# A change to a kernel

A Trainium2 kernel in Tile. Each change is traced through the code before it is run; then its result is given, and at the end why.

## The inputs

From the reference program:

~~~python
D_MODEL = 1024
BATCH = 1
SEQ = 1024
DEPTH = 1
HEAD_DIM = 64
ROPE_THETA = 10000.0
EPS = 1e-6
ATTN_SCALE = HEAD_DIM ** -0.5
Q_BLOCK = 128
DSA_HEADS = 8
DSA_Q_RANK = 256
DSA_KV_RANK = 128
IDX_HEADS = 8
IDX_DIM = 64
IDX_SCALE = IDX_HEADS ** -0.5 * IDX_DIM ** -0.5
DSA_TOPK_MAX = 256
NSA_HEADS = 8
NSA_KV_HEADS = 2
NSA_GROUP = NSA_HEADS // NSA_KV_HEADS
CMP_BLOCK = 32
CMP_STRIDE = 16
SLC_BLOCK = 64
SLC_COUNT = 16
WINDOW = 512
FORCE_BONUS = 1e4
MIX_WIDTH = DSA_HEADS * HEAD_DIM + NSA_HEADS * HEAD_DIM
IN_SIZES = (DSA_Q_RANK, DSA_KV_RANK, IDX_DIM, IDX_HEADS,
            NSA_HEADS * HEAD_DIM, 3 * 2 * NSA_KV_HEADS * HEAD_DIM, NSA_HEADS * 3)
IN_WIDTH = sum(IN_SIZES)
MEM_LEN = 256
XATTN_HEADS = 4
XATTN_HEAD_DIM = 128
D_FF = 4 * D_MODEL
kernel_name = "hybrid_dsa_nsa_memory_block"
~~~

The reference program's inputs, by name, type and shape:

~~~text
x: float32 [1, 1024, 1024]
mem: float32 [1, 256, 1024]
norm1_g: float32 [1, 1024]
w_in: float32 [1, 1024, 1760]
dsa_cq_g: float32 [1, 256]
dsa_ckv_g: float32 [1, 128]
w_dsa_uq: float32 [1, 256, 512]
w_dsa_ukv: float32 [1, 128, 128]
w_idx_q: float32 [1, 256, 512]
idx_k_ln_g: float32 [1, 64]
idx_k_ln_b: float32 [1, 64]
dsa_qn_g: float32 [1, 64]
dsa_kn_g: float32 [1, 64]
nsa_cmp_pe: float32 [1, 2, 32, 64]
w_nsa_cmp: float32 [1, 2, 32, 64, 64]
nsa_qn_g: float32 [1, 64]
nsa_kn_g: float32 [1, 3, 64]
w_out: float32 [1, 1024, 1024]
norm2_g: float32 [1, 1024]
mem_norm_g: float32 [1, 1024]
w_xq: float32 [1, 1024, 512]
w_xk: float32 [1, 1024, 512]
w_xv: float32 [1, 1024, 512]
xq_norm_g: float32 [1, 128]
xk_norm_g: float32 [1, 128]
w_xo: float32 [1, 512, 1024]
norm3_g: float32 [1, 1024]
w_ff_in: float32 [1, 1024, 4096]
w_ff_out: float32 [1, 4096, 1024]
~~~

## The kernel

This version passes the check below. Parts that the changes do not touch are left out, as marked.

~~~python
import math
from contextlib import ExitStack
import numpy as np
import concourse.bass as bass
import concourse.tile as tile
from concourse import mybir
F32 = mybir.dt.float32
F32R = mybir.dt.float32r
BF16 = mybir.dt.bfloat16
U32 = mybir.dt.uint32
I32 = mybir.dt.int32
I16 = mybir.dt.int16
U16 = mybir.dt.uint16
AF = mybir.ActivationFunctionType
ALU = mybir.AluOpType
AX = mybir.AxisListType
PSUM = bass.MemoryType.PSUM
DRAM = bass.MemoryType.DRAM
P = 128
L = 1024
DM = 1024
NT = L // P
BLOCKS = ((0, 2), (2, 3), (5, 3))
EPS = 1e-6
NEG = -1e30
TOPK = 256
IDX_SCALE = 8 ** -0.5 * 64 ** -0.5
XSCALE = 128 ** -0.5
NCMP = 63
KG = 2
NS = 8
RINGS = {
    "p1": {"x4": 4, "relu": 2, "wraw": 3, "whi": 5, "wlo": 4, "c8": 2, "c4": 2, "kraw": 8, "pc": 2},
    "dn": {"x4": 2, "b4": 3, "h": 8, "relu": 2, "wraw": 2, "whi": 4, "wlo": 4},
    "d2": {"x4": 2, "b4": 3, "h": 8, "relu": 2, "wraw": 3, "whi": 6, "wlo": 6},
}
PSUMS = {"p1": {"D": 4, "M": 4}, "main": {"S": 2, "PT": 2, "PV": 1, "D": 2, "M": 1}}
TAGS = {"p1": ("D", "M"), "dn": ("D", "M"), "d2": ("S", "PT")}
PLAN_HEAD = ("ag", "av")
PLAN_MAIN = ("ag",)
PLAN_TAIL = ("ag", "av", "ag")
SLC, WIN, DSA, IDX = 0, 2, 4, 5
_INS = ["x", "mem", "norm1_g", "w_in", "dsa_cq_g", "dsa_ckv_g", "w_dsa_uq", "w_dsa_ukv", "w_idx_q", "idx_k_ln_g",
        "idx_k_ln_b", "dsa_qn_g", "dsa_kn_g", "nsa_cmp_pe", "w_nsa_cmp", "nsa_qn_g", "nsa_kn_g", "w_out", "norm2_g",
        "mem_norm_g", "w_xq", "w_xk", "w_xv", "xq_norm_g", "xk_norm_g", "w_xo", "norm3_g", "w_ff_in", "w_ff_out"]
def shape_constants():
# ... lines 47 to 61 left out
    return {
        "c_ident": np.eye(P, dtype=np.float32),
        "c_cos": np.ascontiguousarray(c2.reshape(NT, P, 64).transpose(1, 0, 2)),
        "c_sin": np.ascontiguousarray(s2.reshape(NT, P, 64).transpose(1, 0, 2)),
        "c_ccos": np.concatenate([c2[end], c2[end]], 0),
        "c_csin": np.concatenate([s2[end], s2[end]], 0),
        "c_causal": causal,
        "c_window": window,
        "c_cmask": np.ascontiguousarray(cm.transpose(1, 0, 2)),
    }
TC_ARGS = {"schedule_with_timeline_sim": True}
T_ATT = (40.0, 170.0, 260.0)
T_MEM, T_DENSE, SPLIT1, HEAD = 25.0, 110.0, 200.0, 80.0
def drain(gen):
    for _ in gen:
        pass
def beside(ga, ta, gb, tb):
    da = db = 0.0
    la = lb = True
    while la or lb:
        if la and (not lb or da * tb <= db * ta):
            w = next(ga, None)
            la = w is not None
            da += w or 0.0
        else:
            w = next(gb, None)
            lb = w is not None
            db += w or 0.0
        if w is not None:
            yield w
def merge(a, b):
    drain(beside(*a, *b))
def chain(*gens):
    for x in gens:
        yield from x
def alternate(*streams):
    streams = list(streams)
    i = 0
    while streams:
        i %= len(streams)
        w = next(streams[i], None)
        if w is None:
            streams.pop(i)
        else:
            i += 1
            yield w
def take(gen, amount):
    done = 0.0
    while done < amount:
        w = next(gen, None)
        if w is None:
            return
        done += w
        yield w
def build(nc, tc, I, C, out):
    v, s, g, te = nc.vector, nc.scalar, nc.gpsimd, nc.tensor
    ctx = ExitStack()
    W = {n: I[n][0] for n in I}
    cst = ctx.enter_context(tc.tile_pool(name="cst", bufs=1))
    dr = ctx.enter_context(tc.tile_pool(name="dr", bufs=1, space=DRAM))
    psum = {"pool": None, "n": None}
    at_pool = tc.tile_pool(name="at", bufs=1, side="right", reuse_waits="tile")
    at = at_pool.__enter__()
    p1_pool, p1_psum = tc.tile_pool(name="p1", bufs=1, reuse_waits="tile"), tc.tile_pool(name="ps1", bufs=1, space=PSUM)
    p1 = p1_pool.__enter__()
    psum.update(pool=p1_psum.__enter__(), n=PSUMS["p1"])
    def pst(tag, shape):
        return psum["pool"].tile(shape, F32, tag=tag, name="ps" + tag, bufs=psum["n"][tag])
    def ring(pool, tag, shape, dt=F32):
        n = RINGS[pool.name if isinstance(pool.name, str) else "dn"][tag]
        return pool.tile(shape, dt, tag=tag, name=tag, bufs=n)
    def row(ap):
        return ap[None, :]
    def const(name, shape, pool=cst):
        t = pool.tile(shape, F32, tag=name, name=name)
        nc.sync.dma_start(t, C[name])
        return t
    def const16(name, shape):
        t = at.tile(shape, BF16, tag=name, name=name)
        f = ring(p1, "x4", shape)
        nc.sync.dma_start(f, C[name])
        v.tensor_copy(t, f)
        return t
    def bcast(name, src, w):
        t = cst.tile([P, w], F32, tag=name, name=name)
        nc.sync.dma_start(t, src.to_broadcast([P, w]))
        return t
    def swap(x):
        return halves(x)[..., ::-1, :]
    def halves(x):
        if len(x.shape) == 2:
            return x.rearrange("p (j i) -> p j i", j=2)
        return x.rearrange("p h (j i) -> p h j i", j=2)
    def mm(o, a, b, start, stop):
        te.matmul(o, a, b, start=start, stop=stop)
    def small(pool, tag, w, dt=F32, bufs=2, p=P):
        return pool.tile([p, w], dt, tag=tag, name=tag, bufs=bufs)
    ident = const("c_ident", [P, P])
    mhalf = cst.tile([P, 1], F32, tag="mhalf", name="mhalf")
    v.memset(mhalf, -0.5)
    def rsqrt_of(pool, ss, n, w, tag):
        ms = small(pool, tag + "ms", w)
        v.tensor_scalar(ms, ss, 1.0 / n, EPS, op0=ALU.mult, op1=ALU.add)
        r = small(pool, tag + "r", w)
        g.tensor_tensor(r, ms, mhalf[:, 0:1].to_broadcast([P, w]), op=ALU.pow)
        return r
    def split_ps(src, hi, lo):
        s.activation(hi, src, AF.Copy)
        v.tensor_tensor(lo, src, hi, op=ALU.subtract)
    plan = {"i": 0, "w": PLAN_MAIN}
    def split_w(raw, hi, lo):
        h, l = plan["w"][plan["i"] % len(plan["w"])]
        plan["i"] += 1
        if h == "a":
            s.activation(hi, raw, AF.Copy)
        elif h == "v":
            v.tensor_copy(hi, raw)
        else:
            g.tensor_scalar(hi, raw, 1.0, 1.0, op0=ALU.mult, op1=ALU.mult)
        (v if l == "v" else g).tensor_tensor(lo, raw, hi, op=ALU.subtract)
    def load_w(pool, shape, *srcs):
        raw = ring(pool, "wraw", shape)
        for dst, src in srcs:
            nc.sync.dma_start(dst(raw), src)
        hi, lo = ring(pool, "whi", shape, F32R), ring(pool, "wlo", shape, F32R)
        split_w(raw, hi, lo)
        return hi, lo
    def to_T(pool, x_t, hi, lo, nk):
        for c in range(0, nk, 4):
            m = min(4, nk - c)
            pt = pst(TAGS[pool.name][1], [P, m, P])
            for j in range(m):
                te.transpose(pt[:, j, :], x_t[:, (c + j) * P:(c + j + 1) * P], ident)
            split_ps(pt, hi[:, c:c + m, :], lo[:, c:c + m, :])
    def norm_T(pool, x_t, gb, hi, lo):
        ss = small(pool, "nss", 1)
        xn = ring(pool, "x4", [P, DM])
        s.activation(xn, x_t, AF.Square, accum_out=ss)
        r = rsqrt_of(pool, ss, DM, 1, "n")
        v.scalar_tensor_tensor(xn, x_t, r[:, 0:1], gb, op0=ALU.mult, op1=ALU.mult)
        to_T(pool, xn, hi, lo, DM // P)
    def gemm(pool, xhi, xlo, nk, nt, wsrc, chunks, consume):
        for ci, parts in enumerate(chunks):
            w = sum(n for _, n in parts)
            gr = []
            for k0 in range(0, nk, KG):
                kn = min(KG, nk - k0)
                srcs, o = [], 0
                for c0, n in parts:
                    srcs.append((lambda r, o=o, n=n: r[:, :, o:o + n],
                                 wsrc[k0 * P:(k0 + kn) * P, c0:c0 + n].rearrange("(k p) n -> p k n", p=P)))
                    o += n
                hi, lo = load_w(pool, [P, kn, w], *srcs)
                gr += [(hi[:, k, :], lo[:, k, :]) for k in range(kn)]
            for t in range(nt):
                pt = pst(TAGS[pool.name][0], [P, w])
                for k in range(nk):
                    wh, wl = gr[k]
                    xh, xl = xhi(t, k), xlo(t, k)
                    mm(pt, xh, wh, k == 0, False)
                    mm(pt, xh, wl, False, False)
                    mm(pt, xl, wh, False, k == nk - 1)
                consume(ci, t, pt)
                yield nk * 3 * w / 2400.0
    def xT(pool, nt):
        xh = pool.tile([P, DM // P, nt * P], F32R, tag="xh", name="xh")
        xl = pool.tile([P, DM // P, nt * P], F32R, tag="xl", name="xl")
        return (xh, xl, lambda t, k: xh[:, k, t * P:(t + 1) * P], lambda t, k: xl[:, k, t * P:(t + 1) * P],
                lambda t: (xh[:, :, t * P:(t + 1) * P], xl[:, :, t * P:(t + 1) * P]))
    def gain(pool, src, tag="x4"):
        gb = ring(pool, tag, [P, DM])
        nc.sync.dma_start(gb, row(src).to_broadcast([P, DM]))
        return gb
    cos = const("c_cos", [P, NT, 64], at)
    sin = const("c_sin", [P, NT, 64], at)
    qg = at.tile([P, 3, 64], F32, tag="qg", name="qg")
    nc.sync.dma_start(qg[:, 0, :], row(W["dsa_qn_g"]).to_broadcast([P, 64]))
    nc.sync.dma_start(qg[:, 1, :], row(W["nsa_qn_g"]).to_broadcast([P, 64]))
    nc.sync.dma_start(qg[:, 2, :], W["nsa_kn_g"][0:1].to_broadcast([P, 64]))
    qgs = at.tile([P, 3, 64], F32, tag="qgs", name="qgs")
    v.tensor_copy(halves(qgs), swap(qg))
    xqg = bcast("xqg", row(W["xq_norm_g"]), 128)
    causal = const16("c_causal", [P, 512])
    window = const16("c_window", [P, 512])
    cmask = const16("c_cmask", [P, NT, 64])
    qraw = [[[dr.tile([P, 4, 256], F32, tag=f"q{k}{t}{c}", name=f"q{k}{t}{c}") for c in range(2)] for t in range(2)]
            for k in range(3)]
    oT_dr = [[dr.tile([P, P], F32, tag=f"o{t}{c}", name=f"o{t}{c}") for c in range(8)] for t in range(NT)]
    KX = [[dr.tile([P, 2, 256], F32R, tag=f"KX{a}{c}", name=f"KX{a}{c}") for c in range(2)] for a in range(2)]
    VX = [[dr.tile([P, 2, 256], F32R, tag=f"VX{a}{c}", name=f"VX{a}{c}") for c in range(2)] for a in range(2)]
    xo_dr = [dr.tile([P, 512], F32, tag=f"xo{t}", name=f"xo{t}") for t in range(NT)]
    def project(pool, pe, st):
        t0, nt = 0, NT
        gb1 = gain(pool, W["norm1_g"])
        xh, xl, xhf, xlf, xt_of = xT(pool, nt)
        for t in range(nt):
            x_t = ring(pool, "x4", [P, DM])
            nc.sync.dma_start(x_t, I["x"][0, (t0 + t) * P:(t0 + t + 1) * P, :])
            norm_T(pool, x_t, gb1, *xt_of(t))
            yield 1.0
        cq = [ring(pool, "c8", [P, nt, 2, P], F32R) for _ in range(2)]
        ckv = [ring(pool, "c4", [P, nt, P], F32R) for _ in range(2)]
        kraw = [ring(pool, "kraw", [P, 6, 64]) for t in range(nt)]
        KT = []
        pc = ring(pool, "pc", [P, 512])
        cqg, ckvg, ctab = pc[:, 0:256], pc[:, 256:384], pc[:, 384:512].rearrange("p (a d) -> p a d", d=64)
# ... lines 268 to 271 left out
        v.tensor_tensor(ctab[:, 0, :], ctab[:, 0, :], qg[:, 2, :], op=ALU.mult)
        v.tensor_tensor(ctab[:, 1, :], ctab[:, 1, :], qgs[:, 2, :], op=ALU.mult)
        kg = ring(pool, "pc", [P, 8, 64])
        lnb = kg[:, 6, :]
        for h, src in enumerate([W["nsa_kn_g"][1:2], W["nsa_kn_g"][1:2], W["nsa_kn_g"][2:3], W["nsa_kn_g"][2:3],
                                 row(W["dsa_kn_g"]), row(W["idx_k_ln_g"]), row(W["idx_k_ln_b"])]):
            nc.sync.dma_start(kg[:, h, :], src.to_broadcast([P, 64]))
        qst = []
        def stage_q(k, c, t, pt):
            if t % 4 == 0:
                qst[:] = [ring(pool, "x4", [P, 4, 256])]
            s.activation(qst[0][:, t % 4, :], pt, AF.Copy)
            if t % 4 == 3:
                nc.sync.dma_start(qraw[k][t // 4][c], qst[0])
        def consume(ci, t, pt):
            T = t0 + t
            if ci in (0, 1):
                w = 256 if ci == 0 else 128
                gn = cqg if ci == 0 else ckvg
                ss = small(pool, "css", 1)
                raw = ring(pool, "relu", [P, 2, 256])
                s.activation(raw[:, 1, :w], pt[:, :w], AF.Square, accum_out=ss)
                s.activation(raw[:, 0, :w], pt[:, :w], AF.Copy)
                r = rsqrt_of(pool, ss, w, 1, "c")
                v.scalar_tensor_tensor(raw[:, 1, :w], raw[:, 0, :w], r[:, 0:1], gn, op0=ALU.mult, op1=ALU.mult)
                dst = [cq[a][:, t, :, :] if ci == 0 else ckv[a][:, t:t + 1, :] for a in range(2)]
                to_T(pool, raw[:, 1, :], dst[0], dst[1], w // P)
            if ci == 1:
                mu = small(pool, "mu", 1)
                v.tensor_reduce(mu, pt[:, 128:192], axis=AX.X, op=ALU.add)
                v.tensor_scalar(mu, mu, -1.0 / 64, None, op0=ALU.mult)
                v.tensor_scalar(kraw[t][:, IDX, :], pt[:, 128:192], mu[:, 0:1], None, op0=ALU.add)
                v.tensor_scalar(st["wi"][:, T, :], pt[:, 192:200], IDX_SCALE, None, op0=ALU.mult)
                s.activation(st["gi"][:, T, :], pt[:, 200:224], AF.Exp, scale=-1.0)
                v.tensor_scalar(st["gi"][:, T, :], st["gi"][:, T, :], 1.0, None, op0=ALU.add)
            if ci in (2, 3):
                stage_q(1, ci - 2, t, pt)
            if ci == 4:
                kd = ring(pool, "relu", [P, 4, 2, 64])
                s.activation(kd, pt.rearrange("p (a d) -> p a d", d=64)[:, :, None, :].to_broadcast([P, 4, 2, 64]), AF.Copy)
                p2 = pst("M", [P, 4, P])
                for a in range(4):
                    te.transpose(p2[:, a, :], kd[:, a, :, :].rearrange("p b d -> p (b d)"), ident)
                for kv in range(2):
                    dst = KT[kv][:, :, t * P:(t + 1) * P]
                    src = p2[:, kv * 2:kv * 2 + 2, :]
                    s.activation(dst, src, AF.Copy)
                    v.tensor_tensor(dst[64:128], src[64:128], dst[64:128], op=ALU.subtract)
            if ci in (5, 6):
                b = ci - 5
                V = st["V"][b]
                s.activation(kraw[t][:, 2 * b:2 * b + 2, :], pt[:, :128].rearrange("p (a d) -> p a d", d=64), AF.Copy)
                split_ps(pt[:, 128:256].rearrange("p (a d) -> p a d", d=64), V[:, T, :, 0, :], V[:, T, :, 1, :])
        def w_in(chunks, first):
            return gemm(pool, xhf, xlf, DM // P, nt, W["w_in"], chunks,
                        lambda ci, t, pt: consume(ci + first, t, pt))
        yield from w_in([[(0, 256)], [(256, 200), (1736, 24)]], 0)
        yield from w_in([[(1224, 256)], [(1480, 256)]], 5)
        for k, name in ((0, "w_dsa_uq"), (2, "w_idx_q")):
            yield from gemm(pool, lambda t, k: cq[0][:, t, k, :], lambda t, k: cq[1][:, t, k, :], 2, nt,
                            W[name], [[(0, 256)], [(256, 256)]],
                            lambda ci, t, pt, k=k: stage_q(k, ci, t, pt))
        def consume_kv(ci, t, pt):
            s.activation(kraw[t][:, DSA, :], pt[:, :64], AF.Copy)
            split_ps(pt[:, 64:128], st["Vd"][:, t0 + t, 0, :], st["Vd"][:, t0 + t, 1, :])
        yield from gemm(pool, lambda t, k: ckv[0][:, t, :], lambda t, k: ckv[1][:, t, :], 1, nt,
                        W["w_dsa_ukv"], [[(0, 128)]], consume_kv)
        def k_prep():
            for t in range(nt):
                T = t0 + t
                kr = kraw[t]
                ta = ring(pool, "relu", [P, 6, 64])
                s.activation(ta, kr, AF.Square)
                ss = small(pool, "kss", 6)
                v.tensor_reduce(ss, ta, axis=AX.X, op=ALU.add)
                r = rsqrt_of(pool, ss, 64, 6, "k")
                v.tensor_tensor(kr, kr, r[:, :, None].to_broadcast([P, 6, 64]), op=ALU.mult)
                g.tensor_tensor(kr, kr, kg[:, 0:6, :], op=ALU.mult)
                g.tensor_tensor(kr[:, IDX, :], kr[:, IDX, :], lnb, op=ALU.add)
                tb = ring(pool, "relu", [P, 6, 64])
                g.tensor_tensor(ta, kr, cos[:, T, None, :].to_broadcast([P, 6, 64]), op=ALU.mult)
                v.tensor_tensor(halves(tb), swap(kr), halves(sin[:, T, :])[:, None, :, :].to_broadcast([P, 6, 2, 32]),
                                op=ALU.mult)
                kd = ring(pool, "x4", [P, 6, 2, 64])
                v.tensor_tensor(kd, ta[:, :, None, :].to_broadcast([P, 6, 2, 64]),
                                tb[:, :, None, :].to_broadcast([P, 6, 2, 64]), op=ALU.add)
                for h0, hn in ((0, 4), (4, 2)):
                    p2 = pst("M", [P, hn, P])
                    for h in range(hn):
                        te.transpose(p2[:, h, :], kd[:, h0 + h, :, :].rearrange("p b d -> p (b d)"), ident)
                    dst = st["K"][:, h0:h0 + hn, T * P:(T + 1) * P]
                    s.activation(dst, p2, AF.Copy)
                    v.tensor_tensor(dst[64:128], p2[64:128], dst[64:128], op=ALU.subtract)
                yield 1.0
        yield from alternate(w_in([[(456, 256)], [(712, 256)]], 2), k_prep())
        KT += [ring(pool, "c8", [P, 2, nt * P], F32R) for _ in range(2)]
        yield from w_in([[(968, 256)]], 4)
        yield from compress(pool, KT, pe, st, ctab)
    def compress(pool, KT, pe, st, ctab):
        nm = NT * 8
        wc = W["w_nsa_cmp"].rearrange("k l d e -> k d l e")
        for kv in range(2):
            cp = pst("D", [P, 2, nm])
            pp = pst("D", [P, 2])
            raws = []
            for j in range(2):
                raw = ring(pool, "x4", [P, 16, 64])
                for dup in range(2):
                    nc.sync.dma_start(raw[dup * 64:dup * 64 + 64], wc[kv][:, j * 16:j * 16 + 16, :])
                raws.append(raw)
            for rr in range(4):
                hi, lo = ring(pool, "whi", [P, 4, P], F32R), ring(pool, "wlo", [P, 4, P], F32R)
                for j in range(2):
                    js = slice(j * 64, j * 64 + 64)
                    split_w(raws[j][:, rr * 4:rr * 4 + 4, :], hi[:, :, js], lo[:, :, js])
                for r in range(4):
                    l = rr * 4 + r
                    for a, w in enumerate((hi, lo)):
                        mm(cp, w[:, r, :], KT[kv][:, :, l::16], l == 0 and a == 0, l == 15 and a == 1)
                    for a, w in enumerate((hi, lo)):
                        mm(pp, w[:, r, :], pe[:, kv, l::16], l == 0 and a == 0, l == 15 and a == 1)
                yield 1.0
            cb = small(pool, "cb", 2, p=64)
            s.activation(cb[:, 0:1], pp[64:128, 1:2], AF.Copy)
            v.tensor_tensor(cb[:, 1:2], pp[0:64, 0:1], cb[:, 0:1], op=ALU.add)
            cT = small(pool, "cT", P, p=64).rearrange("p (a n) -> p a n", a=2)
            s.activation(cT, cp[0:64], AF.Identity, bias=cb[:, 1:2])
            c1 = ring(pool, "relu", [P, 2, nm])[0:64]
            s.activation(c1, cp[64:128], AF.Copy)
            v.tensor_tensor(cT[:, :, 0:nm - 1], cT[:, :, 0:nm - 1], c1[:, :, 1:nm], op=ALU.add)
            p2 = pst("M", [P, P])
            if kv == 0:
                te.transpose(p2[:, 0:64], cT.rearrange("p a n -> p (a n)"), ident[0:64, 0:64])
                ta = ring(pool, "relu", [P, 6, 64])
                ss = small(pool, "kcss", 1)
                s.activation(ta[:, 0, :], p2[:, 0:64], AF.Copy)
                s.activation(ta[:, 1, :], p2[:, 0:64], AF.Square, accum_out=ss)
                r = rsqrt_of(pool, ss, 64, 1, "kc")
                v.tensor_tensor(ta[:, 1, :], ta[:, 0, :], ctab[:, 0, :], op=ALU.mult)
                v.tensor_tensor(halves(ta[:, 2, :]), swap(ta[:, 0, :]), halves(ctab[:, 1, :]), op=ALU.mult)
                v.tensor_tensor(ta[:, 1, :], ta[:, 1, :], ta[:, 2, :], op=ALU.add)
                kcd = ta[:, 4:6, :]
                v.tensor_scalar(kcd, ta[:, 1:2, :].to_broadcast([P, 2, 64]), r[:, 0:1], None, op0=ALU.mult)
                p3 = pst("M", [P, 2, 64])
                te.transpose(p3.rearrange("p a n -> p (a n)"), kcd.rearrange("p a n -> p (a n)"), ident)
                Kc = st["Kc"]
                s.activation(Kc, p3, AF.Copy)
                v.tensor_tensor(Kc[64:128], p3[64:128], Kc[64:128], op=ALU.subtract)
            else:
                Vc = st["Vc"]
                for gg in range(2):
                    te.transpose(p2[0:64, gg * 64:(gg + 1) * 64], cT[:, gg, :], ident[0:64, 0:64])
                split_ps(p2[0:64, :].rearrange("p (a d) -> p a d", a=2), Vc[:, :, 0, :], Vc[:, :, 1, :])
            yield 1.0
    def q_prep(aw, t, kind, hg):
        q = small(aw, "qin", 256).rearrange("p (h d) -> p h d", d=64)
        nc.sync.dma_start(q, qraw[kind][t // 4][hg][:, t % 4, :].rearrange("p (h d) -> p h d", d=64))
        ta = small(aw, "qta", 256, bufs=1).rearrange("p (h d) -> p h d", d=64)
        tb = small(aw, "qtb", 256, bufs=1).rearrange("p (h d) -> p h d", d=64)
        scl = None
        if kind == 2:
            A, B = cos[:, t, :], sin[:, t, :]
        else:
            tab = small(aw, "qtab", 128).rearrange("p (a d) -> p a d", d=64)
            g.tensor_tensor(tab[:, 0, :], cos[:, t, :], qg[:, kind, :], op=ALU.mult)
            g.tensor_tensor(tab[:, 1, :], sin[:, t, :], qgs[:, kind, :], op=ALU.mult)
            A, B = tab[:, 0, :], tab[:, 1, :]
            s.activation(ta, q, AF.Square)
            ss = small(aw, "qss", 4)
            v.tensor_reduce(ss, ta, axis=AX.X, op=ALU.add)
            r = rsqrt_of(aw, ss, 64, 4, "q")
            scl = small(aw, "qscl", 8, bufs=3).rearrange("p (a h) -> p a h", a=2)
            v.tensor_scalar(scl[:, 0, :], r, 0.125, None, op0=ALU.mult)
            v.tensor_scalar(scl[:, 1, :], r, -0.125, None, op0=ALU.mult)
        g.tensor_tensor(ta, q, A[:, None, :].to_broadcast([P, 4, 64]), op=ALU.mult)
        v.tensor_tensor(halves(tb), swap(q), halves(B)[:, None, :, :].to_broadcast([P, 4, 2, 32]), op=ALU.mult)
        qd = small(aw, "qd", 512, bufs=1).rearrange("p (h b d) -> p h b d", h=4, b=2)
        v.tensor_tensor(qd, ta[:, :, None, :].to_broadcast([P, 4, 2, 64]),
                        tb[:, :, None, :].to_broadcast([P, 4, 2, 64]), op=ALU.add)
        own = ("iqh", "iql", 1) if kind == 2 else ("qh", "ql", 2)
        qh = aw.tile([P, 4, P], F32R, tag=own[0], name=own[0], bufs=own[2])
        ql = aw.tile([P, 4, P], F32R, tag=own[1], name=own[1], bufs=own[2])
        p2 = pst("PT", [P, 4, P])
        for h in range(4):
            te.transpose(p2[:, h, :], qd[:, h, :, :].rearrange("p b d -> p (b d)"), ident)
        split_ps(p2, qh, ql)
        return qh, ql, scl
    def chunks_of(n):
        if n <= 4:
            return [(0, n)]
        a = (n + 1) // 2
        return [(0, a), (a, n - a)]
# ... lines 464 to 466 left out
        for hg in range(2):
# ... lines 468 to 488 left out
        hi, lo = small(aw, "tkh", L, U16, 1)[:, :Wd], small(aw, "tkl", L, U16, 1)[:, :Wd]
# ... lines 490 to 564 left out
    def inverse(aw, sums, n, ginv):
        rs = small(aw, "rs", n)
        if ginv is None:
            v.tensor_scalar(rs, sums, 1e-30, None, op0=ALU.max)
        else:
            v.scalar_tensor_tensor(rs, sums, 1e-30, ginv, op0=ALU.max, op1=ALU.mult)
        v.reciprocal(rs, rs)
        return rs
    def values(aw, pv, Ss, V, kt0, nk, first, last):
        for (c, n, S0), (_, _, S1) in zip(*Ss):
            for k in range(0, n, 2):
# ... lines 576 to 580 left out
                ph = aw.tile([P, 2, 2, P], F32R, tag="ph", name="ph", bufs=2)[:, :kn]
                pl = aw.tile([P, 2, 2, P], F32R, tag="pl", name="pl", bufs=2)[:, :kn]
# ... lines 583 to 588 left out
    def finish(aw, t, c, pv):
        tmp = small(aw, "qtb", 256, bufs=1)[0:64].rearrange("p (h q) -> p h q", h=2)
        s.activation(tmp, pv[64:128], AF.Copy)
        oc = small(aw, "oc", P)
        for hh in range(2):
            v.tensor_tensor(oc[hh * 64:hh * 64 + 64], pv[0:64, hh, :], tmp[:, hh, :], op=ALU.add)
        nc.sync.dma_start(oT_dr[t][c], oc)
    def pair(qh, ql, scl, p):
        i = 2 * p
        return ([qh[:, i + a, :] for a in range(2)], [ql[:, i + a, :] for a in range(2)],
                [[scl[:, b, i + a:i + a + 1] for a in range(2)] for b in range(2)])
    def causal_mask(t):
        return lambda c, n: causal[:, 512 - n * P:] if c + n == t + 1 else None
    def ginv_of(st, t, h0, n, br):
        return st["gi"][:, t, :].rearrange("p (h b) -> p h b", b=3)[:, h0:h0 + n, br]
    def nsa(aw, st, t):
        kt0 = max(0, t - 4)
        def win_mask(c, n):
            if kt0 + c + n == t + 1:
                return causal[:, 512 - n * P:]
            return window[:, :n * P] if c == 0 and t >= 4 else None
        def cmp_scores(q, hg, p):
            a = pair(*q, p)
            hs = slice(2 * p, 2 * p + 2)
            sp = pst("S", [P, 2, 64])
            for h in range(2):
                mm(sp[:, h, :], a[0][h], st["Kc"][:, hg, :], True, False)
                mm(sp[:, h, :], a[1][h], st["Kc"][:, hg, :], False, True)
            S = small(aw, "cS", P).rearrange("p (h n) -> p h n", h=2)
            v.tensor_tensor(S, sp, cmask[:, t, None, :].to_broadcast([P, 2, 64]), op=ALU.add)
            mx = small(aw, "cmx", 2)
            v.tensor_reduce(mx, S, axis=AX.X, op=ALU.max)
            v.scalar_tensor_tensor(mx, mx, -1e29, q[2][:, 1, hs], op0=ALU.max, op1=ALU.mult)
            sums = small(aw, "csum", 2)
            for h in range(2):
                s.activation(S[:, h, :], S[:, h, :], AF.Exp, bias=mx[:, h:h + 1],
                             scale=a[2][0][h], accum_out=sums[:, h:h + 1])
            rs = inverse(aw, sums, 2, ginv_of(st, t, hg * 4 + 2 * p, 2, 0))
            g.tensor_tensor(S, S, rs[:, :, None].to_broadcast([P, 2, 64]), op=ALU.mult)
            return S
        def cmp_values(pv, hg, S):
            p2 = pst("PT", [64, 2, P])
            for h in range(2):
                te.transpose(p2[:, h, :], S[:, h, :], ident)
            ph = aw.tile([P, 2, P], F32R, tag="ph", name="cph", bufs=2)[0:64]
            pl = aw.tile([P, 2, P], F32R, tag="pl", name="cpl", bufs=2)[0:64]
            split_ps(p2, ph, pl)
            vc = st["Vc"][:, hg, :, :].rearrange("p l d -> p (l d)")
            mm(pv, vc, ph, True, False)
            mm(pv, vc, pl, False, False)
        for hg in range(2):
            units = []
            for p in range(2):
                acc = []
                def start(S, acc=acc, hg=hg):
                    acc.append(pst("PV", [P, 2, P]))
                    cmp_values(acc[0], hg, S)
                units.append((0.3, lambda q, hg=hg, p=p: cmp_scores(q, hg, p), 0.9, start))
                for b, (kt, mk) in enumerate(((0, causal_mask(t)), (kt0, win_mask))):
                    nk = t + 1 - kt
                    def sc(q, b=b, kt=kt, mk=mk, nk=nk, hg=hg, p=p):
                        return scores(aw, *pair(*q, p), lambda c, e: st["K"][:, 2 * b + hg, c * P:e * P], kt, nk, mk,
                                      ginv_of(st, t, hg * 4 + 2 * p, 2, b + 1))
                    def va(Ss, b=b, kt=kt, nk=nk, hg=hg, p=p, acc=acc):
                        values(aw, acc[0], Ss, lambda k: st["V"][b][:, k, hg, :, :].rearrange("p l d -> p (l d)"),
                               kt, nk, False, b == 1)
                        if b == 1:
                            finish(aw, t, 4 + hg * 2 + p, acc[0])
                    units.append((0.25 * nk, sc, 0.45 * nk, va))
            yield (lambda hg=hg: q_prep(aw, t, 1, hg)), units
    def dsa(aw, st, t):
        for hg in range(2):
            units = []
            for p in range(2):
                def sc(q, p=p):
                    mk = causal_mask(t)
                    if t >= 2:
                        mk = lambda c, n: st["dm"][t][:, c * P:(c + n) * P]
                    return scores(aw, *pair(*q, p), lambda c, e: st["K"][:, DSA, c * P:e * P], 0, t + 1, mk, None)
                def va(Ss, hg=hg, p=p):
                    pv = pst("PV", [P, 2, P])
                    values(aw, pv, Ss, lambda k: st["Vd"][:, k, :, :].rearrange("p l d -> p (l d)"), 0, t + 1, True, True)
                    finish(aw, t, hg * 2 + p, pv)
# ... lines 672 to 677 left out
        for i, (t, (_, units)) in enumerate(groups):
# ... lines 679 to 693 left out
    def tile_work(t):
        return 4 * (1.2 + 0.7 * (t + 1) + 0.7 * min(t + 1, 5)) + 4 * 0.7 * (t + 1) + 2.8
    def attend(aw, st):
        main = attention(aw, st)
        held = []
        def of_tile(t):
            while True:
                x = held.pop() if held else next(main, None)
                if x is None:
                    return
                if x[0] > t:
                    held.append(x)
                    return
                yield x[1]
        for t in range(NT):
            side = index_mask(aw, st, t + 1) if 2 <= t + 1 < NT else iter(())
            for w in beside(of_tile(t), tile_work(t), side, 8 * 0.15 * (t + 2) + 3.4):
                yield t, w
        for x in main:
            yield x
    def until(gen, t, held):
        while True:
            x = held.pop() if held else next(gen, None)
            if x is None:
                return
            if x[0] > t:
                held.append(x)
                return
            yield x[1]
    def memory(pool):
        gbm = gain(pool, W["mem_norm_g"])
        xkg = ring(pool, "h", [P, P])
        nc.sync.dma_start(xkg, row(W["xk_norm_g"]).to_broadcast([P, P]))
        xh, xl, xhf, xlf, xt_of = xT(pool, 2)
        for t in range(2):
            x_t = ring(pool, "b4", [P, DM])
            nc.sync.dma_start(x_t, I["mem"][0, t * P:(t + 1) * P, :])
            norm_T(pool, x_t, gbm, *xt_of(t))
            yield 1.0
        def consume_v(ci, t, pt):
            hl = ring(pool, "h", [P, 2, 256], F32R)
            split_ps(pt, hl[:, 0, :], hl[:, 1, :])
            for a in range(2):
                g.dma_start(VX[a][ci][:, t, :], hl[:, a, :])
        def consume_k(ci, t, pt):
            raw = ring(pool, "relu", [P, 2, P])
            s.activation(raw, pt.rearrange("p (h d) -> p h d", d=P), AF.Copy)
            sq = ring(pool, "relu", [P, 2, P])
            s.activation(sq, raw, AF.Square)
            ss = small(pool, "xkss", 2)
            v.tensor_reduce(ss, sq, axis=AX.X, op=ALU.add)
            r = rsqrt_of(pool, ss, P, 2, "xk")
            for h in range(2):
                v.scalar_tensor_tensor(raw[:, h, :], raw[:, h, :], r[:, h:h + 1], xkg, op0=ALU.mult, op1=ALU.mult)
            hl = ring(pool, "h", [P, 2, 2, P], F32R)
            to_T(pool, raw.rearrange("p h d -> p (h d)"), hl[:, 0], hl[:, 1], 2)
            for a in range(2):
                g.dma_start(KX[a][ci][:, :, t * P:(t + 1) * P], hl[:, a])
        for name, consume in (("w_xk", consume_k), ("w_xv", consume_v)):
            yield from gemm(pool, xhf, xlf, DM // P, 2, W[name], [[(0, 256)], [(256, 256)]], consume)
    def dense(pool, blk):
        t0, nt = BLOCKS[blk]
        xh, xl, xhf, xlf, xt_of = xT(pool, nt)
# ... lines 757 to 764 left out
        for t in range(nt):
            nc.sync.dma_start(x2[t], I["x"][0, (t0 + t) * P:(t0 + t + 1) * P, :])
        def add_to(ci, t, pt):
            dst = x2[t][:, ci * 256:(ci + 1) * 256]
            v.tensor_tensor(dst, pt, dst, op=ALU.add)
# ... lines 770 to 775 left out
        kx = []
        def consume_q(ci, t, pt):
            if t == 0:
                kx[:] = [[ring(pool, "h", [P, 2, 256], F32R) for _ in range(2)] for _ in range(2)]
# ... lines 780 to 836 left out
        for f4 in range(8):
# ... lines 838 to 861 left out
            for c in range(4):
# ... lines 863 to 868 left out
                for t in range(nt):
                    pt = pst(TAGS[pool.name][0], [P, 256])
                    ts_ = slice(t * P, (t + 1) * P)
                    for f in range(4):
                        hh, hl = hs[f]
                        wh, wl = gr[f]
                        mm(pt, hh[:, ts_], wh, f == 0, False)
                        mm(pt, hh[:, ts_], wl, False, False)
                        mm(pt, hl[:, ts_], wh, False, f == 3)
                    add_to(c, t, pt)
                    if f4 == 7:
                        nc.sync.dma_start(out[0, (t0 + t) * P:(t0 + t + 1) * P, c * 256:(c + 1) * 256],
                                          x2[t][:, c * 256:(c + 1) * 256])
                    yield 1.3
    def pe_stack():
        pe = at.tile([P, 2, 32], F32R, tag="pe", name="pe")
        pe2 = ring(p1, "relu", [P, 2, 2, 64])
        for j in range(2):
            nc.sync.dma_start(pe2[0:32, :, j, :], W["nsa_cmp_pe"].rearrange("k l d -> l k d"))
        pp = pst("M", [P, 2, 32])
        for kv in range(2):
            te.transpose(pp[:, kv, :], pe2[0:32, kv, :, :].rearrange("p a d -> p (a d)"), ident[0:32, 0:32])
        s.activation(pe, pp, AF.Copy)
        v.tensor_tensor(pe[64:128], pp[64:128], pe[64:128], op=ALU.subtract)
        return pe
    st = {
        "K": at.tile([P, 6, L], F32R, tag="K", name="K"),
        "V": [at.tile([P, NT, 2, 2, 64], F32R, tag=f"V{b}", name=f"V{b}") for b in range(2)],
        "Vd": at.tile([P, NT, 2, 64], F32R, tag="Vd", name="Vd"),
        "Kc": at.tile([P, 2, 64], F32R, tag="Kc", name="Kc"),
        "Vc": at.tile([64, 2, 2, 64], F32R, tag="Vc", name="Vc"),
        "wi": at.tile([P, NT, 8], F32, tag="wi", name="wi"),
        "gi": at.tile([P, NT, 24], F32, tag="gi", name="gi"),
        "dm": {},
        "ix": set(),
    }
    pe = pe_stack()
    plan["w"] = PLAN_HEAD
    drain(project(p1, pe, st))
    plan["w"] = PLAN_MAIN
    p1_psum.__exit__(None, None, None)
    p1_pool.__exit__(None, None, None)
    psum.update(pool=ctx.enter_context(tc.tile_pool(name="ps", bufs=1, reuse_waits="tile", space=PSUM)), n=PSUMS["main"])
    aw_pool = tc.tile_pool(name="aw", bufs=1, side="right", reuse_waits="tile")
    dn_pool = tc.tile_pool(name="dn", bufs=1, reuse_waits="tile")
    dn = dn_pool.__enter__()
    aw = aw_pool.__enter__()
    d = [dense(dn, 0), dense(dn, 1)]
    att, held = attend(aw, st), []
    merge((until(att, 1, held), T_ATT[0]), (memory(dn), T_MEM))
    merge((until(att, 4, held), T_ATT[1]), (d[0], 2 * T_DENSE))
    merge((until(att, NT, held), T_ATT[2]), (take(d[1], SPLIT1), SPLIT1))
    aw_pool.__exit__(None, None, None)
    at_pool.__exit__(None, None, None)
    d2_pool = tc.tile_pool(name="d2", bufs=1, side="right", reuse_waits="tile")
    plan["w"] = PLAN_TAIL
    last = dense(d2_pool.__enter__(), 2)
    merge((d[1], 3 * T_DENSE - SPLIT1), (take(last, HEAD), HEAD))
    dn_pool.__exit__(None, None, None)
    drain(last)
    d2_pool.__exit__(None, None, None)
    ctx.close()
def kernel(**inputs):
    import concourse.bacc as bacc
    from concourse.bass_utils import run_bass_kernel_spmd
    nc = bacc.Bacc("TRN2", target_bir_lowering=False, num_devices=1)
    arrays, I, C = {}, {}, {}
    for name in _INS:
        a = np.ascontiguousarray(inputs[name])
        arrays[f"in_{name}_dram"] = a
        I[name] = nc.dram_tensor(f"in_{name}_dram", a.shape, mybir.dt.from_np(a.dtype), kind="ExternalInput").ap()
    for name, a in shape_constants().items():
        a = np.ascontiguousarray(a)
        arrays[f"in_{name}_dram"] = a
        C[name] = nc.dram_tensor(f"in_{name}_dram", a.shape, mybir.dt.from_np(a.dtype), kind="ExternalInput").ap()
    out = nc.dram_tensor("out_0_dram", (1, L, DM), F32, kind="ExternalOutput").ap()
# ... lines 945 to 949 left out
~~~

## The check

Each version is built for the chip and then run in the instruction-level simulator with its race detector on. The run must end, and the outputs must be finite and agree with the reference within bounds. A version can fail by a data race, a semaphore race, a deadlock, NaN or inf, wrong values, a read of memory that it has not written, or a refusal by the build. The simulator fills memory that was never written with NaN and refuses most reads of bytes that still belong to an earlier tile. Tile gives a tile its slot at its first write; tiles of one tag take their slots in the order in which the code first writes them, while other ready work may be reordered; a deadlock over slots is found when the kernel is built.

## Change 1, to the kernel above

~~~diff
--- before.py
+++ after.py
@@ -20,6 +20,7 @@
 L = 1024
 DM = 1024
 NT = L // P
+PARTS = ((0, 5), (5, 3))
 BLOCKS = ((0, 2), (2, 3), (5, 3))
 EPS = 1e-6
 NEG = -1e30
@@ -30,12 +31,13 @@
 KG = 2
 NS = 8
 RINGS = {
-    "p1": {"x4": 4, "relu": 2, "wraw": 3, "whi": 5, "wlo": 4, "c8": 2, "c4": 2, "kraw": 8, "pc": 2},
+    "p1": {"x4": 5, "st": 2, "relu": 4, "wraw": 4, "whi": 6, "wlo": 6, "c8": 4, "c4": 2, "kraw": 5, "pc": 2},
+    "p2": {"x4": 3, "st": 1, "relu": 2, "wraw": 2, "whi": 4, "wlo": 4, "c8": 4, "c4": 2, "kraw": 3, "pc": 2},
     "dn": {"x4": 2, "b4": 3, "h": 8, "relu": 2, "wraw": 2, "whi": 4, "wlo": 4},
     "d2": {"x4": 2, "b4": 3, "h": 8, "relu": 2, "wraw": 3, "whi": 6, "wlo": 6},
 }
-PSUMS = {"p1": {"D": 4, "M": 4}, "main": {"S": 2, "PT": 2, "PV": 1, "D": 2, "M": 1}}
-TAGS = {"p1": ("D", "M"), "dn": ("D", "M"), "d2": ("S", "PT")}
+PSUMS = {"p1": {"D": 4, "M": 3, "C": 1}, "main": {"S": 2, "PT": 2, "PV": 1, "D": 2, "M": 1}}
+TAGS = {"p1": ("D", "M", "C"), "p2": ("D", "M", "D"), "dn": ("D", "M"), "d2": ("S", "PT")}
 PLAN_HEAD = ("ag", "av")
 PLAN_MAIN = ("ag",)
 PLAN_TAIL = ("ag", "av", "ag")
@@ -70,8 +72,7 @@
         "c_cmask": np.ascontiguousarray(cm.transpose(1, 0, 2)),
     }
 TC_ARGS = {"schedule_with_timeline_sim": True}
-T_ATT = (40.0, 170.0, 260.0)
-T_MEM, T_DENSE, SPLIT1, HEAD = 25.0, 110.0, 200.0, 80.0
+PACE, REST, HEAD = 1.35, 120.0, 80.0
 def drain(gen):
     for _ in gen:
         pass
@@ -91,6 +92,29 @@
             yield w
 def merge(a, b):
     drain(beside(*a, *b))
+def together(att, fill, flags):
+    da = df = 0.0
+    tile_ = need = -1
+    la = lf = True
+    held = False
+    while la:
+        held = held and "projected" not in flags
+        if lf and need < tile_ and (held or df <= da * PACE):
+            w = next(fill, None)
+            lf = w is not None
+            if isinstance(w, tuple):
+                need = w[1]
+            else:
+                df += w or 0.0
+        else:
+            assert not held
+            x = next(att, None)
+            la = x is not None
+            if la and x[1] is None:
+                held = True
+            elif la:
+                tile_ = x[0]
+                da += x[1]
 def chain(*gens):
     for x in gens:
         yield from x
@@ -126,7 +150,8 @@
     p1 = p1_pool.__enter__()
     psum.update(pool=p1_psum.__enter__(), n=PSUMS["p1"])
     def pst(tag, shape):
-        return psum["pool"].tile(shape, F32, tag=tag, name="ps" + tag, bufs=psum["n"][tag])
+        return psum["pool"].tile(shape, F32, tag=tag, name="ps" + tag, bufs=psum["n"][tag],
+                                 padded_shape=[P, 512 // int(np.prod(shape[2:]))] + list(shape[2:]))
     def ring(pool, tag, shape, dt=F32):
         n = RINGS[pool.name if isinstance(pool.name, str) else "dn"][tag]
         return pool.tile(shape, dt, tag=tag, name=tag, bufs=n)
@@ -244,14 +269,14 @@
     causal = const16("c_causal", [P, 512])
     window = const16("c_window", [P, 512])
     cmask = const16("c_cmask", [P, NT, 64])
-    qraw = [[[dr.tile([P, 4, 256], F32, tag=f"q{k}{t}{c}", name=f"q{k}{t}{c}") for c in range(2)] for t in range(2)]
+    qraw = [[[dr.tile([P, n, 256], F32, tag=f"q{k}{t}{c}", name=f"q{k}{t}{c}") for c in range(2)] for t, n in PARTS]
             for k in range(3)]
     oT_dr = [[dr.tile([P, P], F32, tag=f"o{t}{c}", name=f"o{t}{c}") for c in range(8)] for t in range(NT)]
     KX = [[dr.tile([P, 2, 256], F32R, tag=f"KX{a}{c}", name=f"KX{a}{c}") for c in range(2)] for a in range(2)]
     VX = [[dr.tile([P, 2, 256], F32R, tag=f"VX{a}{c}", name=f"VX{a}{c}") for c in range(2)] for a in range(2)]
     xo_dr = [dr.tile([P, 512], F32, tag=f"xo{t}", name=f"xo{t}") for t in range(NT)]
-    def project(pool, pe, st):
-        t0, nt = 0, NT
+    def project(pool, part, pe, st):
+        t0, nt = PARTS[part]
         gb1 = gain(pool, W["norm1_g"])
         xh, xl, xhf, xlf, xt_of = xT(pool, nt)
         for t in range(nt):
@@ -278,11 +303,11 @@
             nc.sync.dma_start(kg[:, h, :], src.to_broadcast([P, 64]))
         qst = []
         def stage_q(k, c, t, pt):
-            if t % 4 == 0:
-                qst[:] = [ring(pool, "x4", [P, 4, 256])]
-            s.activation(qst[0][:, t % 4, :], pt, AF.Copy)
-            if t % 4 == 3:
-                nc.sync.dma_start(qraw[k][t // 4][c], qst[0])
+            if t == 0:
+                qst[:] = [ring(pool, "st", [P, nt, 256])]
+            s.activation(qst[0][:, t, :], pt, AF.Copy)
+            if t == nt - 1:
+                nc.sync.dma_start(qraw[k][part][c], qst[0])
         def consume(ci, t, pt):
             T = t0 + t
             if ci in (0, 1):
@@ -325,17 +350,9 @@
         def w_in(chunks, first):
             return gemm(pool, xhf, xlf, DM // P, nt, W["w_in"], chunks,
                         lambda ci, t, pt: consume(ci + first, t, pt))
-        yield from w_in([[(0, 256)], [(256, 200), (1736, 24)]], 0)
-        yield from w_in([[(1224, 256)], [(1480, 256)]], 5)
-        for k, name in ((0, "w_dsa_uq"), (2, "w_idx_q")):
-            yield from gemm(pool, lambda t, k: cq[0][:, t, k, :], lambda t, k: cq[1][:, t, k, :], 2, nt,
-                            W[name], [[(0, 256)], [(256, 256)]],
-                            lambda ci, t, pt, k=k: stage_q(k, ci, t, pt))
         def consume_kv(ci, t, pt):
             s.activation(kraw[t][:, DSA, :], pt[:, :64], AF.Copy)
             split_ps(pt[:, 64:128], st["Vd"][:, t0 + t, 0, :], st["Vd"][:, t0 + t, 1, :])
-        yield from gemm(pool, lambda t, k: ckv[0][:, t, :], lambda t, k: ckv[1][:, t, :], 1, nt,
-                        W["w_dsa_ukv"], [[(0, 128)]], consume_kv)
         def k_prep():
             for t in range(nt):
                 T = t0 + t
@@ -363,16 +380,25 @@
                     s.activation(dst, p2, AF.Copy)
                     v.tensor_tensor(dst[64:128], p2[64:128], dst[64:128], op=ALU.subtract)
                 yield 1.0
-        yield from alternate(w_in([[(456, 256)], [(712, 256)]], 2), k_prep())
         KT += [ring(pool, "c8", [P, 2, nt * P], F32R) for _ in range(2)]
         yield from w_in([[(968, 256)]], 4)
-        yield from compress(pool, KT, pe, st, ctab)
-    def compress(pool, KT, pe, st, ctab):
-        nm = NT * 8
+        yield from w_in([[(0, 256)], [(256, 200), (1736, 24)]], 0)
+        pair_ = (w_in([[(1224, 256)], [(1480, 256)]], 5), compress(pool, part, KT, pe, st, ctab))
+        yield from (alternate if part == 0 else chain)(*pair_)
+        yield from gemm(pool, lambda t, k: ckv[0][:, t, :], lambda t, k: ckv[1][:, t, :], 1, nt,
+                        W["w_dsa_ukv"], [[(0, 128)]], consume_kv)
+        yield from alternate(w_in([[(456, 256)], [(712, 256)]], 2), k_prep())
+        for k, name in ((0, "w_dsa_uq"), (2, "w_idx_q")):
+            yield from gemm(pool, lambda t, k: cq[0][:, t, k, :], lambda t, k: cq[1][:, t, k, :], 2, nt,
+                            W[name], [[(0, 256)], [(256, 256)]],
+                            lambda ci, t, pt, k=k: stage_q(k, ci, t, pt))
+    def compress(pool, part, KT, pe, st, ctab):
+        t0, nt = PARTS[part]
+        m0, nm = t0 * 8, nt * 8
         wc = W["w_nsa_cmp"].rearrange("k l d e -> k d l e")
         for kv in range(2):
-            cp = pst("D", [P, 2, nm])
-            pp = pst("D", [P, 2])
+            cp = pst(TAGS[pool.name][2], [P, 2, nm])
+            pp = pst("M", [P, 2]) if part == 0 else None
             raws = []
             for j in range(2):
                 raw = ring(pool, "x4", [P, 16, 64])
@@ -388,17 +414,21 @@
                     l = rr * 4 + r
                     for a, w in enumerate((hi, lo)):
                         mm(cp, w[:, r, :], KT[kv][:, :, l::16], l == 0 and a == 0, l == 15 and a == 1)
-                    for a, w in enumerate((hi, lo)):
+                    for a, w in enumerate((hi, lo) if part == 0 else ()):
                         mm(pp, w[:, r, :], pe[:, kv, l::16], l == 0 and a == 0, l == 15 and a == 1)
                 yield 1.0
-            cb = small(pool, "cb", 2, p=64)
-            s.activation(cb[:, 0:1], pp[64:128, 1:2], AF.Copy)
-            v.tensor_tensor(cb[:, 1:2], pp[0:64, 0:1], cb[:, 0:1], op=ALU.add)
-            cT = small(pool, "cT", P, p=64).rearrange("p (a n) -> p a n", a=2)
-            s.activation(cT, cp[0:64], AF.Identity, bias=cb[:, 1:2])
+            cb = st["cb"][kv]
+            if part == 0:
+                b1 = small(pool, "cb1", 1, p=64)
+                s.activation(b1, pp[64:128, 1:2], AF.Copy)
+                v.tensor_tensor(cb, pp[0:64, 0:1], b1, op=ALU.add)
+            cT = st["cT"][kv]
+            s.activation(cT[:, :, m0:m0 + nm], cp[0:64], AF.Identity, bias=cb[:, 0:1])
             c1 = ring(pool, "relu", [P, 2, nm])[0:64]
             s.activation(c1, cp[64:128], AF.Copy)
-            v.tensor_tensor(cT[:, :, 0:nm - 1], cT[:, :, 0:nm - 1], c1[:, :, 1:nm], op=ALU.add)
+            skip = 1 if part == 0 else 0
+            dst = cT[:, :, m0 + skip - 1:m0 + nm - 1]
+            v.tensor_tensor(dst, dst, c1[:, :, skip:], op=ALU.add)
             p2 = pst("M", [P, P])
             if kv == 0:
                 te.transpose(p2[:, 0:64], cT.rearrange("p a n -> p (a n)"), ident[0:64, 0:64])
@@ -414,25 +444,28 @@
                 v.tensor_scalar(kcd, ta[:, 1:2, :].to_broadcast([P, 2, 64]), r[:, 0:1], None, op0=ALU.mult)
                 p3 = pst("M", [P, 2, 64])
                 te.transpose(p3.rearrange("p a n -> p (a n)"), kcd.rearrange("p a n -> p (a n)"), ident)
-                Kc = st["Kc"]
+                Kc = st["Kc"][part] = at.tile([P, 2, 64], F32R, tag="Kc", name="Kc", bufs=2)
                 s.activation(Kc, p3, AF.Copy)
                 v.tensor_tensor(Kc[64:128], p3[64:128], Kc[64:128], op=ALU.subtract)
             else:
-                Vc = st["Vc"]
+                Vc = st["Vc"][part] = at.tile([64, 2, 2, 64], F32R, tag="Vc", name="Vc", bufs=2)
                 for gg in range(2):
                     te.transpose(p2[0:64, gg * 64:(gg + 1) * 64], cT[:, gg, :], ident[0:64, 0:64])
                 split_ps(p2[0:64, :].rearrange("p (a d) -> p a d", a=2), Vc[:, :, 0, :], Vc[:, :, 1, :])
             yield 1.0
+    def part_of(t):
+        return max(i for i, (a, _) in enumerate(PARTS) if a <= t)
     def q_prep(aw, t, kind, hg):
         q = small(aw, "qin", 256).rearrange("p (h d) -> p h d", d=64)
-        nc.sync.dma_start(q, qraw[kind][t // 4][hg][:, t % 4, :].rearrange("p (h d) -> p h d", d=64))
+        part = part_of(t)
+        nc.sync.dma_start(q, qraw[kind][part][hg][:, t - PARTS[part][0], :].rearrange("p (h d) -> p h d", d=64))
         ta = small(aw, "qta", 256, bufs=1).rearrange("p (h d) -> p h d", d=64)
         tb = small(aw, "qtb", 256, bufs=1).rearrange("p (h d) -> p h d", d=64)
         scl = None
         if kind == 2:
             A, B = cos[:, t, :], sin[:, t, :]
         else:
-            tab = small(aw, "qtab", 128).rearrange("p (a d) -> p a d", d=64)
+            tab = small(aw, "qtab", 128, bufs=1).rearrange("p (a d) -> p a d", d=64)
             g.tensor_tensor(tab[:, 0, :], cos[:, t, :], qg[:, kind, :], op=ALU.mult)
             g.tensor_tensor(tab[:, 1, :], sin[:, t, :], qgs[:, kind, :], op=ALU.mult)
             A, B = tab[:, 0, :], tab[:, 1, :]
@@ -612,8 +645,8 @@
             hs = slice(2 * p, 2 * p + 2)
             sp = pst("S", [P, 2, 64])
             for h in range(2):
-                mm(sp[:, h, :], a[0][h], st["Kc"][:, hg, :], True, False)
-                mm(sp[:, h, :], a[1][h], st["Kc"][:, hg, :], False, True)
+                mm(sp[:, h, :], a[0][h], st["Kc"][part_of(t)][:, hg, :], True, False)
+                mm(sp[:, h, :], a[1][h], st["Kc"][part_of(t)][:, hg, :], False, True)
             S = small(aw, "cS", P).rearrange("p (h n) -> p h n", h=2)
             v.tensor_tensor(S, sp, cmask[:, t, None, :].to_broadcast([P, 2, 64]), op=ALU.add)
             mx = small(aw, "cmx", 2)
@@ -633,7 +666,7 @@
             ph = aw.tile([P, 2, P], F32R, tag="ph", name="cph", bufs=2)[0:64]
             pl = aw.tile([P, 2, P], F32R, tag="pl", name="cpl", bufs=2)[0:64]
             split_ps(p2, ph, pl)
-            vc = st["Vc"][:, hg, :, :].rearrange("p l d -> p (l d)")
+            vc = st["Vc"][part_of(t)][:, hg, :, :].rearrange("p l d -> p (l d)")
             mm(pv, vc, ph, True, False)
             mm(pv, vc, pl, False, False)
         for hg in range(2):
@@ -706,20 +739,13 @@
                     return
                 yield x[1]
         for t in range(NT):
+            if t == PARTS[1][0] - 1:
+                yield t, None
             side = index_mask(aw, st, t + 1) if 2 <= t + 1 < NT else iter(())
             for w in beside(of_tile(t), tile_work(t), side, 8 * 0.15 * (t + 2) + 3.4):
                 yield t, w
         for x in main:
             yield x
-    def until(gen, t, held):
-        while True:
-            x = held.pop() if held else next(gen, None)
-            if x is None:
-                return
-            if x[0] > t:
-                held.append(x)
-                return
-            yield x[1]
     def memory(pool):
         gbm = gain(pool, W["mem_norm_g"])
         xkg = ring(pool, "h", [P, P])
@@ -881,7 +907,7 @@
                                           x2[t][:, c * 256:(c + 1) * 256])
                     yield 1.3
     def pe_stack():
-        pe = at.tile([P, 2, 32], F32R, tag="pe", name="pe")
+        pe = p1.tile([P, 2, 32], F32R, tag="pe", name="pe")
         pe2 = ring(p1, "relu", [P, 2, 2, 64])
         for j in range(2):
             nc.sync.dma_start(pe2[0:32, :, j, :], W["nsa_cmp_pe"].rearrange("k l d -> l k d"))
@@ -895,35 +921,45 @@
         "K": at.tile([P, 6, L], F32R, tag="K", name="K"),
         "V": [at.tile([P, NT, 2, 2, 64], F32R, tag=f"V{b}", name=f"V{b}") for b in range(2)],
         "Vd": at.tile([P, NT, 2, 64], F32R, tag="Vd", name="Vd"),
-        "Kc": at.tile([P, 2, 64], F32R, tag="Kc", name="Kc"),
-        "Vc": at.tile([64, 2, 2, 64], F32R, tag="Vc", name="Vc"),
+        "Kc": {},
+        "Vc": {},
+        "cT": [at.tile([64, 2, 64], F32, tag=f"cT{kv}", name=f"cT{kv}") for kv in range(2)],
+        "cb": [at.tile([64, 1], F32, tag=f"cb{kv}", name=f"cb{kv}") for kv in range(2)],
         "wi": at.tile([P, NT, 8], F32, tag="wi", name="wi"),
         "gi": at.tile([P, NT, 24], F32, tag="gi", name="gi"),
         "dm": {},
         "ix": set(),
     }
+    for kv in range(2):
+        v.memset(st["cT"][kv], 0.0)
     pe = pe_stack()
     plan["w"] = PLAN_HEAD
-    drain(project(p1, pe, st))
+    drain(project(p1, 0, pe, st))
     plan["w"] = PLAN_MAIN
     p1_psum.__exit__(None, None, None)
     p1_pool.__exit__(None, None, None)
     psum.update(pool=ctx.enter_context(tc.tile_pool(name="ps", bufs=1, reuse_waits="tile", space=PSUM)), n=PSUMS["main"])
     aw_pool = tc.tile_pool(name="aw", bufs=1, side="right", reuse_waits="tile")
     dn_pool = tc.tile_pool(name="dn", bufs=1, reuse_waits="tile")
-    dn = dn_pool.__enter__()
     aw = aw_pool.__enter__()
-    d = [dense(dn, 0), dense(dn, 1)]
-    att, held = attend(aw, st), []
-    merge((until(att, 1, held), T_ATT[0]), (memory(dn), T_MEM))
-    merge((until(att, 4, held), T_ATT[1]), (d[0], 2 * T_DENSE))
-    merge((until(att, NT, held), T_ATT[2]), (take(d[1], SPLIT1), SPLIT1))
+    flags = set()
+    def fill():
+        with tc.tile_pool(name="p2", bufs=1, reuse_waits="tile") as p2:
+            yield from project(p2, 1, pe, st)
+        flags.add("projected")
+        dn = dn_pool.__enter__()
+        yield from memory(dn)
+        for blk in range(2):
+            yield "attended", sum(BLOCKS[blk]) - 1
+            yield from dense(dn, blk)
+    rest = fill()
+    together(attend(aw, st), rest, flags)
     aw_pool.__exit__(None, None, None)
     at_pool.__exit__(None, None, None)
     d2_pool = tc.tile_pool(name="d2", bufs=1, side="right", reuse_waits="tile")
     plan["w"] = PLAN_TAIL
     last = dense(d2_pool.__enter__(), 2)
-    merge((d[1], 3 * T_DENSE - SPLIT1), (take(last, HEAD), HEAD))
+    merge((rest, REST), (take(last, HEAD), HEAD))
     dn_pool.__exit__(None, None, None)
     drain(last)
     d2_pool.__exit__(None, None, None)
~~~

### Trace

**Step 1. Inventory of the diff.**
- `PARTS`: rows in two parts, 5 and 3 tiles.
- `RINGS`: p1 resized, new p2, new tag `st`. `PSUMS`/`TAGS`: p1 D 4, M 3, C 1; third entry for compress.
- `together` replaces the first three `merge` calls.
- `pst` gains `padded_shape`.
- `qraw` is sized per part; `stage_q` uses `st`.
- `project` and `compress` take a part and are reordered; `cT`, `cb` move to `at`; Kc, Vc become one tile per part.
- `q_prep` indexes by part; `qtab` has one buffer.
- `attend` yields `t, None` at t=4.
- `pe` moves to p1.
- The driver opens p2 and dn inside `fill`.

**Step 2. PSUM shapes and banks.** Does `512 // int(np.prod(shape[2:]))` ever fall below the requested size? `[P, w]` gives 512; `[P,4,P]` gives 4; `[P,2,40]` gives 12, or 480 words; `[P,2,24]` gives 21, or 504 words; `[64,2,P]` gives `[P,4,128]`. Each is at most 512 words, one 2 KiB bank. p1 holds 4+3+1 = 8 banks, main 2+2+1+2+1 = 8. Both equal the chip's eight.

**Step 3. Accumulation groups in compress.** In part 0 `cp` is in C and `pp` in M, with gemm in D, while `alternate` interleaves them. The Trainium skill's PSUM page says a `first_mm` clears bits over its bank and quadrants; these groups lie in separate banks. In part 1 `cp` is in D, and `chain` finishes w_in 5 and 6 first. `pp` is None, and its loop runs over `()`, so neither `pp` nor the closed p1's `pe` is read. The bias code is under `if part == 0`.

**Step 4. Compressed blocks by number.** Part 0: m0=0, nm=40. `KT[kv][:, :, l::16]` over 640 columns gives 40 per half, matching `cp`. `cT` 0..39 is written; skip=1 makes `dst` 0..38 and `c1` 1..39, both 39 long. Part 1: m0=40, nm=24; `cT` 40..63 is written, `dst` is 39..62 and `c1` 0..23, both 24 long. Block 39 keeps its first half from part 0 and receives the second here.

Does tile 4 see the unfinished block 39? Its tokens are 624..655, and tile 4 ends at 639, so a causal compression mask hides it (the mask builder is left out). The transpose reads all 64 columns; 40..63 in part 0 come from `v.memset(st["cT"][kv], 0.0)`. Zero rows give ss=0 and `(0+EPS)` to the power -0.5, finite. No NaN starts here.

**Step 5. Who writes `cb`, Kc and Vc.** `cb` is written in part 0 from `pp` and `b1` and persists in `at`. Kc[0] must survive Kc[1], since part 0 attention may still run; both carry `bufs=2`, so the second takes the other slot. Readers use `st["Kc"][part_of(t)]`; part_of(4)=0, part_of(5)=1. Vc is alike, and the entries exist if the emission order of step 8 holds.

**Step 6. Project order and slots.** KT is appended before w_in chunk 4, which fills it. kraw slots 2b come from chunks 5 and 6, IDX from chunk 1, DSA from `consume_kv`; all precede `k_prep`. cq and ckv precede their gemms. With `c8` 4, KT and cq coexist.

Can a ring of p2 lock? `x4` 3: gb1, x_t and xn are live together, and the next x_t takes a slot freed by an earlier tile. compress needs two raws. `whi` 4 equals the four groups of an nk=8 chunk; the next chunk follows the last matmul of the previous one. `relu` 2 holds ta and tb; in compress, c1 dies before the next kv. `st` 1: the next chunk waits on a DMA already written. `M` 1: p3 depends through kcd on the last reads of p2.
In part 0, `whi` 6 covers w_in's four plus two for compress, whose matmuls directly follow each pair. Every wait points backward in the code.

**Step 7. Query staging.** For nt=5, t=0 allocates `[P,5,256]`, t=4 sends it to `qraw[k][0][c]`; for nt=3, t=2 sends. `q_prep` reads `t - PARTS[part][0]`: t=4 reads 4, t=5 reads 0, t=7 reads 2. All are in range.
`qtab` with one buffer: its readers are the products into ta and tb, both single-buffered and earlier than the next writer. No new cycle follows.

**Step 8. Can attention be emitted ahead of part 1's writes?** A read of `qraw[..][1]` written first in the code would not be ordered after them. `yield t, None` comes at t=4, before `index_mask(aw, st, 5)` is built. `together` sets held; if part 1 is not yet projected, tile_ is 3 and need is -1, so only fill advances until `flags.add("projected")`, after every write of project. `assert not held` is unreachable while fill lives.
Before that, `of_tile(3)` pulls only the first item of tile 4. How far attention prefetches is partly left out; with two NSA and two DSA groups per tile, one group of lookahead stays within tile 4.

**Step 9. Dense against attention.** need=1 releases block 0 at tile_ 2, need=4 releases block 1 at tile_ 5: the points where `until(att, 1)` and `until(att, 4)` stopped. memory precedes dense, so KX and VX are written.

Could `rest` hand a tuple to `beside`, where `da += w or 0.0` would raise? tile_work totals 346 and the side work about 60, so about 406 × 1.35 = 548. Fill before the second tuple is about 78 + 23 + 220 = 321, so it is consumed earlier, and REST 120 agrees with the remainder. These weights are estimates, but the margin is wide.

**Step 10. Space in the first phase, bytes.** at: cos and sin 4096, qg and qgs 1536, masks 3072, K 24576, V 16384, Vd 4096, Kc 1024, Vc 2048, cT 1024, cb 64, wi and gi 1024: 58944. cst: 1056.
p1 in KiB: 20+10+8+8+12+12+20+5+7.5+4, plus 40 for xh and xl, is 146.5, or 150016; pe 256; 14 small tags × 2 × 32 = 896. The sum is 211168, against about 208 KiB = 212992 on the skill's SBUF page. The former layout comes to 211104, so growth is 64 bytes.
In the second phase p2 is about 87 KiB; dn's printed rings, x2 among them in `b4`, plus xh and xl come to less, about 85 KiB. Against dn, `at` grows 2368 and `qtab` gives back 512; aw is left out, so no total is formed.

**Step 11. Pools and operands.** p2 closes before dn opens, both on the left; aw stacks on at on the right; d2 follows at's exit. `g` receives no PSUM operand in the changed lines. `dst[64:128]` and `cp[64:128]` reads are by ScalarE and VectorE, which may read PSUM.

**Step 12. Weighing.** No fault follows from a printed line. The remaining risks are second-phase space with aw unseen and attention's lookahead. The riskiest new access is tile 5's read of part 1's queries and Kc, closed by `yield t, None` with `held = held and "projected" not in flags`. The forecast is that the version builds and agrees with the reference.

Verdict before the run: it passes the check (chance of passing: 77 in 100).

### Result

The version passed the check.

## Why change 1 passed

A near version deadlocked:

~~~text
DeadlockException: Deadlock detected!
Tile x4_4366 (needed by I-4367, InstDMACopy from kernel.py::404) is waiting for a slot of tag 'x4' (without tag= or offset=, a tile's tag is its name) of pool 'p2' (bufs=3); all of that tag's slots are held by x4_3734, x4_3737, x4_4363.
Tile whi_3740 (needed by I-3742, InstActivation from kernel.py::200) is waiting for a slot of tag 'whi' (without tag= or offset=, a tile's tag is its name) of pool 'p2' (bufs=4); all of that tag's slots are held by whi_3634, whi_3640, whi_3646, whi_3652.
[cut]
~~~

From that version to this one:

~~~diff
--- before.py
+++ after.py
@@ -37,6 +37,6 @@
     "d2": {"x4": 2, "b4": 3, "h": 8, "relu": 2, "wraw": 3, "whi": 6, "wlo": 6},
 }
-PSUMS = {"p1": {"D": 4, "M": 4}, "main": {"S": 2, "PT": 2, "PV": 1, "D": 2, "M": 1}}
-TAGS = {"p1": ("D", "M"), "p2": ("D", "M"), "dn": ("D", "M"), "d2": ("S", "PT")}
+PSUMS = {"p1": {"D": 4, "M": 3, "C": 1}, "main": {"S": 2, "PT": 2, "PV": 1, "D": 2, "M": 1}}
+TAGS = {"p1": ("D", "M", "C"), "p2": ("D", "M", "D"), "dn": ("D", "M"), "d2": ("S", "PT")}
 PLAN_HEAD = ("ag", "av")
 PLAN_MAIN = ("ag",)
@@ -151,5 +151,6 @@
     psum.update(pool=p1_psum.__enter__(), n=PSUMS["p1"])
     def pst(tag, shape):
-        return psum["pool"].tile(shape, F32, tag=tag, name="ps" + tag, bufs=psum["n"][tag])
+        return psum["pool"].tile(shape, F32, tag=tag, name="ps" + tag, bufs=psum["n"][tag],
+                                 padded_shape=[P, 512 // int(np.prod(shape[2:]))] + list(shape[2:]))
     def ring(pool, tag, shape, dt=F32):
         n = RINGS[pool.name if isinstance(pool.name, str) else "dn"][tag]
@@ -383,5 +384,6 @@
         yield from w_in([[(968, 256)]], 4)
         yield from w_in([[(0, 256)], [(256, 200), (1736, 24)]], 0)
-        yield from alternate(w_in([[(1224, 256)], [(1480, 256)]], 5), compress(pool, part, KT, pe, st, ctab))
+        pair_ = (w_in([[(1224, 256)], [(1480, 256)]], 5), compress(pool, part, KT, pe, st, ctab))
+        yield from (alternate if part == 0 else chain)(*pair_)
         yield from gemm(pool, lambda t, k: ckv[0][:, t, :], lambda t, k: ckv[1][:, t, :], 1, nt,
                         W["w_dsa_ukv"], [[(0, 128)]], consume_kv)
@@ -396,5 +398,5 @@
         wc = W["w_nsa_cmp"].rearrange("k l d e -> k d l e")
         for kv in range(2):
-            cp = pst("D", [P, 2, nm])
+            cp = pst(TAGS[pool.name][2], [P, 2, nm])
             pp = pst("M", [P, 2]) if part == 0 else None
             raws = []
~~~

The easiest break was a slot cycle in `p2`, where w_in holds all four `whi` slots for a whole chunk. The near version ran `alternate` there. After w_in's first tile, compress wrote its weights next and needed a `whi`. The message shows this: a `whi` needed by an `InstActivation` (the hi copy in `split_w`) waits while four `whi` tiles hold every slot.

Those slots are freed by the matmuls of w_in's later tiles. Their `pt` shares tag `D` with `cp`, and `cp`, taken earlier in code order, is first written by a matmul that needs the missing `whi`. So `pt` likely waits behind `cp`; the message is cut before any `D` line. The waiting `x4` follows: compress's raws cannot be freed.

`(alternate if part == 0 else chain)(*pair_)` keeps part 1 right: w_in's matmuls all precede compress, although p2's `cp` is still in `D`. Part 0 still alternates, but `cp` is in `C` and `whi` is 6, four plus two. The deciding rule is the stated one: one tag's tiles are first written in code order, and a slot cycle is found at build. The near version yields no program for a chip.

The trace in hindsight. Step 6 decided it: it counted `whi` 4 against w_in's four groups in p2, and 6 against four plus two in part 0. Its weakness is omission: step 3 credits `chain` only with separating accumulation groups, and step 6 never says that alternating in p2 would lock `whi` and `D`; step 12 names tile 5's reads as riskiest instead. Recounted: 211168 bytes in the first phase, 211104 formerly, and 346 plus 60 of attention weight. The pass settles, for the check, the second-phase space and attention's lookahead, which steps 8 and 10 left open on omitted lines; step 4 also relied on the unseen mask, and step 9 on estimated weights.

To carry over. When two generators that share pools are interleaved, count the slots one holds across its yields against what the other writes first, and check whether a second shared tag's first-write order makes the releasing work wait behind the blocked one.
